# Encoder layer with Hyena, recurrent, attention and expert-choice branches

A Trainium2 kernel in raw Bass, and a series of changes to it. Each change is traced through the code, then its result is given.

The kernel runs one encoder layer over 1024 tokens of width 1024: three mixing branches, a residual norm, a router that picks 128 tokens for each of 16 experts, and a final norm. Each engine has its own program in one block; named semaphores order the engines, and most SBUF buffers are offsets into one hand-laid `arena` whose regions are reused from phase to phase. In the expert phase SP loads twelve weight chunks per expert into `wraw`, ScalarE copies each into the high half of a `wsplit` slot and raises `s_whi`, VectorE (GpSimd for the first four) writes the low half and raises `s_wlo`, and TensorE multiplies and raises `s_wcu`. GpSimd gathers token rows for each expert and scatters the gated results with an accumulating DMA into `acc_dram`, one scatter at a time through `s_sc`. At the end SP loads the sums into `fin`, and VectorE, ScalarE and GpSimd normalise them for the store.

## The inputs

The reference program's inputs, by name, type and shape:

~~~text
x: float32 [1, 1024, 1024]
ln_in_g: float32 [1024]
ln_in_b: float32 [1024]
w_in: float32 [1, 1024, 2336]
hy_conv_w: float32 [1, 3, 768]
hy_conv_b: float32 [1, 768]
hy_ffn_w1: float32 [1, 33, 64]
hy_ffn_b1: float32 [1, 64]
hy_sin_f1: float32 [1, 64]
hy_ffn_w2: float32 [1, 64, 64]
hy_ffn_b2: float32 [1, 64]
hy_sin_f2: float32 [1, 64]
hy_ffn_w3: float32 [1, 64, 1024]
hy_skip: float32 [1, 2, 256]
lru_conv_w: float32 [1, 4, 256]
lru_conv_b: float32 [1, 256]
lru_wa: float32 [1, 2, 4, 64, 64]
lru_ba: float32 [1, 2, 256]
lru_wx: float32 [1, 2, 4, 64, 64]
lru_bx: float32 [1, 2, 256]
lru_lambda: float32 [1, 2, 256]
mla_q_norm_g: float32 [1, 768]
mla_w_uq: float32 [1, 768, 768]
mla_kv_norm_g: float32 [1, 256]
mla_w_ukv: float32 [1, 256, 1024]
group_norm_g: float32 [1, 1024]
w_out: float32 [1, 1024, 1024]
ln_mix_g: float32 [1, 1024]
ln_mix_b: float32 [1, 1024]
router_w: float32 [1, 1024, 16]
exp_w_gate: float32 [1, 16, 1024, 1024]
exp_w_up: float32 [1, 16, 1024, 1024]
exp_w_down: float32 [1, 16, 1024, 1024]
ln_ffn_g: float32 [1, 1024]
ln_ffn_b: float32 [1, 1024]
~~~

## The kernel

This version passes the check below. Parts that the changes do not touch are left out, as marked.

~~~python
import numpy as np
import concourse.bass as bass
from concourse import mybir
from contextlib import ExitStack
F32 = mybir.dt.float32
F32R = mybir.dt.float32r
U32 = mybir.dt.uint32
ALU = mybir.AluOpType
ACT = mybir.ActivationFunctionType
AX = mybir.AxisListType
P = 128
D = 1024
T = 1024
KT = D // P
TT = T // P
HALF = 512
HYW = D // 4
LRW = D // 4
NH, DV, DR = 8, 64, 32
DQ = DV + DR
QL, KVL = 12 * DV, 4 * DV
FFN, POS = 64, 33
NE, CAP = 16, 2 * T // 16
NE2 = 32 + NE
NIN = 3 * HYW + 2 * LRW + QL + KVL + DR
EPS = 1e-5
ALPHA = 2.0 ** 0.25
SCALE = float(DQ) ** -0.5
LRU_C = 8.0
MAGIC = 1.5 * 2.0 ** 23
TWO_PI_HI = 6.28125
TWO_PI_LO = 2.0 * np.pi - 6.28125
PI_IN = 3.1415925
C_HYW, C_HYB, C_LRW, C_LRB = 0, 18, 24, 32
C_BA, C_BX, C_LAM, C_QG, C_KVG = 34, 38, 42, 46, 52
C_GN, C_LG, C_LB, N_PAR = 54, 62, 70, 78
def shape_constants():
# ... lines 38 to 49 left out
    deltas = np.abs(np.linspace(lo, hi, HYW, dtype=f32))
    window = np.exp((-t * deltas[None, :]).astype(np.float64)).astype(f32)
    j = np.arange(HALF)
    w = np.pi * (2 * j + 1) / (2.0 * T)
    fall = np.concatenate([w, np.pi - w])
    n = order[:, None]
    tau = (np.arange(HALF) + 0.5)[:, None]
    inv = 1.0 / T
    rope = 10000.0 ** (-np.arange(0, DR, 2, dtype=f32) / f32(DR))
    rang = (np.arange(T, dtype=f32)[:, None] * rope.astype(f32)[None, :]).astype(np.float64).T
    out = {
        "c_tab": tab, "c_pos": z[order].T, "c_win": window[order],
        "c_fc": np.cos(n * w), "c_fs": np.sin(n * w),
        "c_dc": np.cos(tau * fall), "c_ds": np.sin(tau * fall),
        "c_ic": (np.cos(tau * fall) * inv).T, "c_is": (np.sin(tau * fall) * inv).T,
        "c_rot": rot,
        "c_cos": np.concatenate([np.cos(rang), np.cos(rang)] * (P // DR)),
        "c_sin": np.concatenate([-np.sin(rang), np.sin(rang)] * (P // DR)),
    }
    return {k: np.ascontiguousarray(v, dtype=f32) for k, v in out.items()}
def encoder(nc, A, out):
    ctx = ExitStack()
    with ctx:
        def sem(name):
            return ctx.enter_context(nc.semaphore(name))
        WORDS, ARENA_AT = 53200, 16512
        arena = nc.alloc_sbuf_tensor_at("arena", [P, WORDS], F32, offset=ARENA_AT)
        psum = ctx.enter_context(nc.psum_tensor("psum", [P, 8 * HALF], F32))
        def mem(at, *dims, p0=0, p1=P):
            n = int(np.prod(dims))
            assert at + n <= WORDS
            return shaped(arena[p0:p1, at:at + n], dims)
        def shaped(v, dims):
# ... lines 83 to 88 left out
            return v
        def parts(at, *dims, p1=P):
            n = int(np.prod(dims))
            both = nc.alloc_sbuf_tensor_at(f"split_at_{at}_{dims[-1]}", [P, 2 * n], F32R, offset=ARENA_AT + 4 * at)
            return shaped(both[0:p1, 0:n], dims), shaped(both[0:p1, n:2 * n], dims), shaped(both[0:p1, 0:n].bitcast(F32), dims)
        def bank(b, n=1, p0=0, p1=P):
            return psum[p0:p1, HALF * b:HALF * (b + n)]
        def dram(name, shape):
            return nc.dram_tensor(name, shape, F32, kind="Internal").ap()
# ... lines 98 to 174 left out
        gin, bin_ = mem(9168, D), mem(10192, D)
        gmix, bmix = mem(11216, D), mem(12240, D)
        o_sq = mem(52176, HALF)
        xres, x1t = mem(46032, 2, D), mem(48080, 2, D)
        x1T = [mem(27600, D), mem(52176, D)]
        rw = mem(24528, KT, NE)
        accb = mem(50128, 2, D)
        affT = mem(9168, T // 2, p1=NE2)
        WC, WS = 12, 4
        wraw = mem(28624, WC, 4 * HALF)
        wsplit = [parts(12240 + 4096 * i, 4, HALF) for i in range(WS)]
        xe, xeT, hidT = mem(976, 2, D), parts(3024, KT, CAP), parts(7120, KT, CAP)
        sil, hid, ye = mem(5072, 2, HALF), mem(6096, D), mem(9168, 2, D)
        best, idxs = mem(10192, 4, CAP, p1=NE2), mem(10704, CAP, p1=NE2).bitcast(U32)
        pick = mem(10832, 3, NE)
        gff, bff = mem(28624, D), mem(29648, D)
        fin = mem(16336, TT, D)
        fin_rstd = mem(696, TT)
        s_tab, s_par, s_wint, s_fmat = sem("tables_ld"), sem("params_ld"), sem("window_ld"), sem("filter_mats_ld")
        s_x = [sem(f"x_ld{i}") for i in range(3)]
        s_eps, s_parT, s_parc = sem("eps_set"), sem("params_turned"), sem("params_copied")
        s_fmm, s_arg, s_sin, s_f3 = sem("ffn_psum"), sem("sine_arg"), sem("sine_done"), sem("filter_psum")
        s_hw, s_hab = sem("filter_windowed"), sem("filter_folded")
        s_st, s_sd, s_xn, s_xst, s_xp, s_xT = sem("in_stats"), sem("in_root"), sem("in_normed"), sem("xhat_stored"), sem("x_turned"), sem("xT_done")
        s_dft, s_fodd, s_kf = sem("filter_sums_psum"), sem("filter_odd_copied"), sem("spectra_done")
        s_w = [sem(f"w_in_ld{i}") for i in range(3)]
        s_pj, s_pja, s_pjv = sem("proj_psum"), sem("proj_read_act"), sem("proj_read_dve")
        s_ut, s_uta, s_utv = sem("hyena_turned"), sem("hyena_copied_act"), sem("hyena_copied_dve")
        s_dmat = sem("dft_ld")
        s_fold, s_uf, s_yf, s_yfu = sem("folded"), sem("spectrum_psum"), sem("product_done"), sem("product_used")
        s_inv, s_od, s_z = sem("inverse_psum"), sem("odd_copied"), sem("z_done")
        s_hsd, s_hyn, s_hyT, s_hyc = sem("hyena_root"), sem("hyena_normed"), sem("hyena_back_psum"), sem("hyena_out")
# ... lines 207 to 218 left out
        s_gb, s_rw, s_gff = sem("gains_ld"), sem("router_w_ld"), sem("ffn_gains_ld")
        s_xh = [sem(f"xhat_ld{i}") for i in range(2)]
        s_res, s_mix, s_mixu, s_mst, s_msd, s_x1 = sem("residual"), sem("mix_psum"), sem("mix_read"), sem("mix_stats"), sem("mix_root"), sem("x1_done")
        s_x1st, s_acst, s_acc = [sem(f"x1_stored{i}") for i in range(2)], [sem(f"acc_stored{i}") for i in range(2)], sem("acc_scaled")
        s_x1p, s_x1ta, s_x1tv, s_lg = sem("x1_turned"), sem("x1T_act"), sem("x1T_dve"), sem("logits")
        s_rm, s_re, s_aff, s_afT = sem("router_max"), sem("router_exp"), sem("affinity"), sem("affinity_turned")
        s_topk, s_idxp, s_idxc = sem("topk_done"), sem("idx_turned"), sem("idx_ready")
        s_wc, s_wcu = [sem(f"expert_w_ld{c}") for c in range(WC)], sem("expert_w_used")
        s_ie, s_xe = sem("expert_idx"), [sem(f"xe_gathered{i}") for i in range(2)]
        s_xep, s_xea, s_xev = sem("xe_turned"), sem("xeT_act"), sem("xeT_dve")
        s_whi, s_wlo = sem("expert_w_high"), sem("expert_w_split")
        s_sil, s_hid = sem("silu_done"), sem("hidden_done")
        s_ht, s_hta, s_htv = sem("hid_turned"), sem("hidT_act"), sem("hidT_dve")
        s_yea, s_yev, s_sc = sem("ye_act"), sem("ye_dve"), sem("scattered")
        s_fx, s_out = s_wc[0:TT], sem("out_stored")
        s_fst, s_fsd, s_fg, s_fi, s_fn, s_fo = sem("final_stats"), sem("final_root"), sem("final_gained"), sem("final_inverse"), sem("final_normed"), sem("final_done")
        s_dve, s_act, s_pool = sem("dve_chain"), sem("act_chain"), sem("pool_chain")
        def links(eng, chain):
            count = [0]
            def link(ins):
                count[0] += 1
                ins.then_inc(chain, 1)
                eng.wait_ge(chain, count[0])
            return link
        def tokens(ap):
            return ap.rearrange("(t p) d -> p t d", p=P)
        def rows(ap):
            return ap.rearrange("(k p) n -> p k n", p=P)
        def flat(ap3):
            return ap3.rearrange("p a b -> p (a b)")
        def reverse(m, a, b):
            return u_hy[:, m, T - 1 - a:T - 1 - b:-1]
# ... lines 251 to 254 left out
        PROJ = ([(P * m, P) for m in range(10)] + [(KV0 + P * m, P) for m in range(2)] + [(KR0, DR)]
                + [(CQ0 + P * m, P) for m in range(6)])
        N_HY, I_LR, I_LG, I_KV, I_KR, I_CQ = 6, 6, 8, 10, 12, 13
        CHUNKS = [(256 * c, 256) for c in range(5)] + [(KV0, 256), (KR0, DR)] + [(CQ0 + 256 * c, 256) for c in range(3)]
        LAST = [1, 3, 5, 7, 9, 11, 12, 14, 16, 18]
        def chunk_of(i):
            return min(c for c in range(len(CHUNKS)) if LAST[c] >= i)
        def proj_bank(i):
            return 2 * (i % 2) if i < N_HY else 6 if i < I_LG else 4 + 2 * (i % 2)
        def proj_before(i):
            return max([j for j in range(i) if proj_bank(j) == proj_bank(i)], default=None)
        def dve_reads(i):
            return sum(j not in (I_LG, I_LG + 1, I_KR) for j in range(i + 1))
        def act_read(i):
            if i in (I_KV, I_KV + 1):
                return s_sq, i - I_KV + 1
            return (s_sq, i - I_CQ + 3) if i >= I_CQ else (s_pja, min(i, I_KV) + 1)
        HEADS = [("key", i) for i in range(4)] + [("rope", 0), ("query", 0), ("rope", 1), ("query", 1), ("query", 2), ("query", 3)]
        U_HEAD0 = HEADS.index(("query", 0))
        N_UNIT = NH * TT
        WOUT_AT = [TT * h + qt for h in range(3, 7) for qt in (5, 7)]
        GROUPS_AT = [N_UNIT - 7, N_UNIT - 5, N_UNIT - 3, N_UNIT - 2]
        def heads_bank(u):
            return 4 + 2 * (u % 2)
        def dve_heads(u):
            return sum(kind != "rope" for kind, _ in HEADS[:u + 1])
        block = ctx.enter_context(nc.Block())
        @block.sync
        def _(sp):
# ... lines 284 to 316 left out
            def load_w(c):
                c0, w = CHUNKS[c]
                if c >= 3:
                    sp.wait_ge(s_pj, LAST[c - 3] + 1)
                sp.dma_start(win_w[:, c % 3, :, 0:w], w_in[:, :, c0:c0 + w]).then_inc(s_w[c % 3], 16)
# ... lines 322 to 332 left out
            for dst, name, n_k, d0 in ((wq, "mla_w_uq", 6, 0), (wqr, "mla_w_uq", 6, DV), (wk, "mla_w_ukv", 2, 0), (wv, "mla_w_ukv", 2, DV)):
                w = dst.shape[2] // NH
                for k in range(n_k):
                    src = A[name][0, P * k:P * k + P, :].rearrange("p (h n) -> p h n", h=NH)[:, :, d0:d0 + w]
                    sp.dma_start(dst[:, k, :].rearrange("p (h n) -> p h n", h=NH), src).then_inc(s_mw, 16)
            sp.wait_ge(s_z, 8)
            for dst, name in ((rot, "c_rot"), (cos_t, "c_cos"), (sin_t, "c_sin")):
                sp.dma_start(dst, A[name]).then_inc(s_rope, 16)
            load_w(5)
            sp.wait_ge(s_zero, 1)
# ... lines 343 to 356 left out
            for dst, src in ((gin, A["ln_in_g"]), (bin_, A["ln_in_b"]), (gmix, A["ln_mix_g"][0]), (bmix, A["ln_mix_b"][0])):
                sp.dma_start(dst, src.partition_broadcast(P)).then_inc(s_gb, 16)
            for i in range(2):
                sp.dma_start(xres[:, i, :], xh_tok[:, i, :]).then_inc(s_xh[i], 16)
            sp.wait_ge(s_oT, TT)
            sp.dma_start(rw, rows(A["router_w"][0])).then_inc(s_rw, 16)
            def load_chunk(e, c):
                if c < 8:
                    half, kind, k = c // 4, ("exp_w_gate", "exp_w_up")[c % 4 // 2], c % 2
                else:
                    half, kind, k = c % 2, "exp_w_down", (c - 8) // 2
                w = A[kind][0]
                w = w[e] if isinstance(e, int) else w[bass.ds(e, 1)].rearrange("a k n -> (a k) n")
                src = w[HALF * k:HALF * k + HALF, HALF * half:HALF * half + HALF]
                sp.dma_start(wraw[:, c].rearrange("p (k n) -> p k n", k=4), rows(src)).then_inc(s_wc[c], 16)
# ... lines 372 to 375 left out
                if i + 2 < TT:
                    sp.wait_ge(s_mixu, i + 1)
                    sp.dma_start(xres[:, i % 2, :], xh_tok[:, i + 2, :]).then_inc(s_xh[i % 2], 16)
            sp.wait_ge(s_mix, TT)
            for c in range(1, 8):
                load_chunk(0, c)
            sp.wait_ge(s_lg, TT)
            for i in range(2):
                sp.wait_ge(s_acst[i], 16 * TT // 2)
            for c in range(8, WC):
                load_chunk(0, c)
            with sp.Fori(1, NE) as e:
                for c in range(WC):
                    sp.wait_ge(s_wlo, WC * e + (c + 1 - WC))
                    load_chunk(e, c)
            sp.wait_ge(s_wlo, WC * (NE - 1) + 1)
            for dst, name in ((gff, "ln_ffn_g"), (bff, "ln_ffn_b")):
                sp.dma_start(dst, A[name][0].partition_broadcast(P)).then_inc(s_gff, 16)
            sp.wait_ge(s_sc, 16 * NE)
            for i in range(TT):
                sp.dma_start(fin[:, i, :], acc_tok[:, i, :]).then_inc(s_fx[i], 16)
            for i in range(TT):
                sp.wait_ge(s_fo, i + 1)
                sp.dma_start(out_tok[:, i, :], fin[:, i, :]).then_inc(s_out, 16)
            sp.wait_ge(s_out, 16 * TT)
        @block.gpsimd
        def _(pool):
            link = links(pool, s_pool)
            pool.memset(eps, EPS).then_inc(s_eps, 1)
            for nt in range(8):
                pool.wait_ge(s_hw, nt + 1)
                fwd, bwd = hw[:, nt % 2, 0:HALF], hw[:, nt % 2, HALF:]
                if nt == 0:
                    link(pool.memset(bwd[0:1, :], 0.0))
                pool.tensor_tensor(hf[:, nt, 0, :], fwd, bwd, ALU.add)
                pool.tensor_tensor(hf[:, nt, 1, :], fwd, bwd, ALU.subtract).then_inc(s_hab, 1)
            pool.wait_ge(s_z, 8)
            pool.memset(lruw, 0.0).then_inc(s_zero, 1)
            pool.memset(kr, 0.0).then_inc(s_zero, 1)
            pool.wait_ge(s_gb, 64)
            for i in range(TT):
                res = xres[:, i % 2, :]
                pool.wait_ge(s_xh[i % 2], 16 * (i // 2 + 1))
                link(pool.tensor_tensor(res, res, gin, ALU.mult))
                pool.tensor_tensor(res, res, bin_, ALU.add).then_inc(s_res, 1)
            def gather(e, n):
                copied, col = 2 * e + 2, slice(e, e + 1) if isinstance(e, int) else bass.ds(e, 1)
                pool.tensor_copy(idx_e[:, n:n + 1], idx_t[:, col]).then_inc(s_ie, 1)
                pool.tensor_copy(gate_e[:, n % 2:n % 2 + 1], gate_t[:, col]).then_inc(s_ie, 1)
                pool.wait_ge(s_ie, copied)
                if not isinstance(e, int):
                    pool.tensor_tensor(idle[:, 0:1], eps, eps, ALU.add)
                pool.indirect_dma_start(xe[:, n % 2, :], None, x1_dram,
                                        bass.IndirectOffsetOnAxis(ap=idx_e[:, n:n + 1], axis=0)).then_inc(s_xe[n % 2], 16)
            def finish(e, n, more):
                pool.wait_ge(s_yea, e + 1)
                pool.wait_ge(s_yev, e + 1)
                if more:
                    gather(e + 2, (n + 2) % 4)
                if not (isinstance(e, int) and e == 0):
                    pool.wait_ge(s_sc, 16 * e)
                if not isinstance(e, int):
                    pool.tensor_tensor(idle[:, 1:2], eps, eps, ALU.add)
                pool.indirect_dma_start(acc_dram, bass.IndirectOffsetOnAxis(ap=idx_e[:, n:n + 1], axis=0),
                                        ye[:, n % 2, :], None, compute_op=ALU.add).then_inc(s_sc, 16)
            for c in range(WS):
                _, lo, hi = wsplit[c]
                pool.wait_ge(s_whi, c + 1)
                pool.tensor_tensor(flat(lo), wraw[:, c], flat(hi), ALU.subtract).then_inc(s_wlo, 1)
            for i in range(2):
                pool.wait_ge(s_x1st[i], 16 * TT // 2)
                pool.wait_ge(s_acst[i], 16 * TT // 2)
            pool.wait_ge(s_idxc, 1)
            gather(0, 0)
            gather(1, 1)
            finish(0, 0, True)
            finish(1, 1, True)
            with pool.Fori(0, (NE - 4) // 4) as group:
                for i in range(2, 6):
                    finish(4 * group + i, i % 4, True)
            finish(NE - 2, (NE - 2) % 4, False)
            finish(NE - 1, (NE - 1) % 4, False)
            pool.wait_ge(s_gff, 32)
            for i in range(TT):
                pool.wait_ge(s_fn, i + 1)
                pool.tensor_tensor(fin[:, i, :], fin[:, i, :], bff, ALU.add).then_inc(s_fo, 1)
        @block.scalar
        def _(act):
            link = links(act, s_act)
            a = act.activation
            def sines(layer):
                for j in range(2):
                    act.wait_ge(s_arg, 2 * layer + j + 1)
                    h = slice(HALF * j, HALF * j + HALF)
                    a((h1, h2)[layer][:, h], warg[:, h], ACT.Sin).then_inc(s_sin, 1)
            def in_root(i):
                act.wait_ge(s_st, i + 1)
                a(sd[:, i % 2:i % 2 + 1], mv[:, i % 2, 1:2], ACT.Sqrt, bias=eps).then_inc(s_sd, 1)
            def x_copy(i):
                act.wait_ge(s_xp, i + 1)
                src = bank(4 + 2 * (i % 2), 2)
                for k in range(KT):
                    ins = a(xT[:, k, P * i:P * i + P], src[:, P * k:P * k + P], ACT.Identity,
                            scale=par[:, C_LG + k:C_LG + k + 1], bias=par[:, C_LB + k:C_LB + k + 1])
                ins.then_inc(s_xT, 1)
# ... lines 481 to 496 left out
            for jt in range(4):
                act.wait_ge(s_dft, jt + 1)
                if jt:
                    act.wait_ge(s_kf, 4 * jt)
                a(fodd[:, 0, :], bank(4 * (jt % 2) + 1), ACT.Copy).then_inc(s_fodd, 1)
                a(fodd[:, 1, :], bank(4 * (jt % 2) + 3), ACT.Copy).then_inc(s_fodd, 1)
            def hy_copy(m):
                act.wait_ge(s_ut, 2 * m + 1)
                a(g_hy[:, m // 2, :, 0, P * (m % 2):P * (m % 2) + P],
                  bank(4).rearrange("p (i c) -> p i c", i=4), ACT.Copy).then_inc(s_uta, 1)
            act.wait_ge(s_xst, 16 * TT)
            for m in range(N_HY):
# ... lines 509 to 516 left out
            def odd_copies(o):
                for i in range(4):
                    act.wait_ge(s_inv, 4 * o + i + 1)
                    if i or o:
                        act.wait_ge(s_z, 4 * o + i)
                    a(odd, bank(i)[:, HYW:], ACT.Copy).then_inc(s_od, 1)
            def lr_centre(c):
                act.wait_ge(s_pj, I_LR + c + 1)
                a(xr[:, c, :], bank(6, 2), ACT.Identity, scale=par[:, C_LRW + 4 + c:C_LRW + 5 + c],
                  bias=par[:, C_LRB + c:C_LRB + c + 1]).then_inc(s_pja, 1)
# ... lines 527 to 559 left out
            def squares(i, n):
                act.wait_ge(s_pj, i + 1)
                if n:
                    act.wait_ge(s_ssq, n)
                a(sq, bank(proj_bank(i), 2), ACT.Square).then_inc(s_sq, 1)
            def rms_root(dst, n, k):
                act.wait_ge(s_ssq, n)
                a(dst, bank(2, 2), ACT.Sqrt, scale=1.0 / k, bias=eps).then_inc(s_rsd, 1)
# ... lines 568 to 602 left out
            def head_high(h, part):
                if h >= 2:
                    act.wait_ge(s_qk, TT * (h - 1))
                if part == 0:
                    a(qs[h % 2][0][0:DQ, :], q_at[h // 4][:, h % 4, :], ACT.Copy).then_inc(s_qkh, 1)
                else:
                    a(ks[h % 2][0][0:DV, :], k_at[h // 4][:, h % 4, :], ACT.Copy).then_inc(s_qkh, 1)
            def rotary_high(slot):
                a(ks[slot][0][DV:DQ, :], kr[DV:DQ, :], ACT.Copy).then_inc(s_qkh, 1)
            def probs_copy(n):
                act.wait_ge(s_tr, 2 * n + 1)
                if n >= 2:
                    act.wait_ge(s_pv, n - 1)
                a(pT[:, n % 2, 0:HALF], bank(4), ACT.Copy).then_inc(s_pta, 1)
# ... lines 617 to 629 left out
            for n in range(NH * TT):
# ... lines 631 to 646 left out
                if n in GROUPS_AT:
                    g, c = divmod(GROUPS_AT.index(n), 2)
                    act.wait_ge(s_qkl, 2 * NH + 2)
                    act.wait_ge(s_rb, 3)
                    a((y_hy, y_lru)[g][0][:, c, :], (yT_hy, hs)[g][:, c, :], ACT.Copy).then_inc(s_yh, 1)
            probs_copy(NH * TT - 1)
            def y_copy(t):
                act.wait_ge(s_oT, t + 1)
                o4 = bank(6 + t % 2).rearrange("p (c t) -> p c t", c=4)
                a(y_at[0][0][:, :, P * t:P * t + P], o4[:, 0:2, :], ACT.Copy)
                a(y_at[1][0][:, :, P * t:P * t + P], o4[:, 2:4, :], ACT.Copy).then_inc(s_yh, 1)
            for t in range(TT + 1):
                if t < TT:
                    act.wait_ge(s_ov, NH * TT - TT + t + 1)
                    link(a(o_sq, o_at[:, t, :], ACT.Square, accum_out=ass[:, t:t + 1]))
                    a(asd[:, t:t + 1], ass[:, t:t + 1], ACT.Sqrt, scale=1.0 / (NH * DV), bias=eps).then_inc(s_osd, 1)
                if t:
                    y_copy(t - 1)
            def router_exp(i):
                act.wait_ge(s_rm, i + 1)
                a(aff[:, i % 4, 32 * (i // 4):32 * (i // 4) + NE], bank(6)[:, NE * (i % 2):NE * (i % 2) + NE], ACT.Exp, bias=rmx[:, i % 2:i % 2 + 1],
                  accum_out=rsm[:, i % 2:i % 2 + 1]).then_inc(s_re, 1)
            for i in range(TT + 2):
                if i < TT:
                    act.wait_ge(s_mst, i + 1)
                    a(sd[:, i % 2:i % 2 + 1], mv[:, i % 2, 1:2], ACT.Sqrt, bias=eps).then_inc(s_msd, 1)
                    act.wait_ge(s_x1, i + 1)
                    if i >= 2:
                        act.wait_ge(s_acst[i % 2], 16 * (i // 2))
                    else:
                        act.wait_ge(s_yl, 2)
                    a(accb[:, i % 2, :], x1t[:, i % 2, :], ACT.Copy, scale=ALPHA).then_inc(s_acc, 1)
                    act.wait_ge(s_acc, i + 1)
                    act.dma_start(acc_tok[:, i, :], accb[:, i % 2, :]).then_inc(s_acst[i % 2], 16)
                if 1 <= i <= TT:
                    act.wait_ge(s_x1p, 2 * i - 1)
                    if i >= 3:
                        act.wait_ge(s_lg, i - 2)
                    a(x1T[(i - 1) % 2][:, 0:HALF], bank(4), ACT.Copy).then_inc(s_x1ta, 1)
                if i >= 2:
                    router_exp(i - 2)
            def high(e, c):
                act.wait_ge(s_wc[c], 16 * e + 16)
                if not (isinstance(e, int) and WC * e + c < WS):
                    act.wait_ge(s_wcu, WC * e + (c + 1 - WS))
                a(flat(wsplit[c % WS][0]), wraw[:, c], ACT.Copy).then_inc(s_whi, 1)
            def turned(dst, b, bank_, event, n, done):
                act.wait_ge(event, n)
                a(flat(dst[0])[:, HALF * b:HALF * b + HALF], bank(bank_), ACT.Copy).then_inc(done, 1)
            def expert(e, slot, first, last):
                for c in range(WC):
                    ahead = c + WS - 1
                    if (ahead < WC or not last) and not (first and slot == 0 and ahead < WS):
                        high(e + ahead // WC, ahead % WC)
                    if c in (1, 5):
                        act.wait_ge(s_wcu, WC * e + (c + 1))
                        a(sil[:, c // 4, :], bank(c // 2), ACT.Silu).then_inc(s_sil, 1)
                    if c in (5, 8):
                        turned(hidT, c // 8, 4, s_ht, 2 * e + c // 8 + 1, s_hta)
                    if c in (7, 9) and not last:
                        turned(xeT, c // 9, 5, s_xep, 2 * e + 2 + c // 9 + 1, s_xea)
                    if c == 10:
                        act.wait_ge(s_wcu, WC * e + 11)
                        if not first:
                            act.wait_ge(s_sc, 16 * e - 16)
                        a(ye[:, slot, 0:HALF], bank(6), ACT.Copy, scale=gate_e[:, slot:slot + 1]).then_inc(s_yea, 1)
            for i in range(2):
                act.wait_ge(s_x1st[i], 16 * TT // 2)
            act.wait_ge(s_lg, TT)
            act.wait_ge(s_mixu, TT)
            act.wait_ge(s_x1, TT)
            for c in range(WS):
                high(0, c)
            act.wait_ge(s_idxc, 1)
            for b in range(2):
                turned(xeT, b, 4 + b, s_xep, b + 1, s_xea)
            expert(0, 0, True, False)
# ... lines 724 to 729 left out
            for i in range(TT):
                act.wait_ge(s_fst, i + 1)
                a(sd[:, i % 2:i % 2 + 1], mv[:, i % 2, 1:2], ACT.Sqrt, bias=eps).then_inc(s_fsd, 1)
                act.wait_ge(s_fi, i + 1)
                act.wait_ge(s_fg, i + 1)
                a(fin[:, i, :], fin[:, i, :], ACT.Copy, scale=fin_rstd[:, i:i + 1]).then_inc(s_fn, 1)
        @block.tensor
        def _(pe):
            mm = pe.matmul
            def x_turn(i):
                pe.wait_ge(s_xn, i + 1)
                if i >= 2:
                    pe.wait_ge(s_xT, i - 1)
                for k in range(KT):
                    ins = pe.transpose(bank(4 + 2 * (i % 2), 2)[:, P * k:P * k + P], xr_in[:, i % 3, P * k:P * k + P], ident)
                ins.then_inc(s_xp, 1)
# ... lines 746 to 748 left out
            pe.wait_ge(s_par, 16 * 20)
            pe.transpose(bank(0)[:, 0:N_PAR], prow, ident[0:N_PAR, 0:N_PAR]).then_inc(s_parT, 1)
            pe.transpose(bank(1, p1=FFN)[:, 0:4], frow, ident[0:4, 0:4]).then_inc(s_parT, 1)
            pe.wait_ge(s_parc, 2)
            for j in range(2):
                mm(bank(j, p1=FFN), w1, pos_t[:, HALF * j:HALF * j + HALF], start=True, stop=True).then_inc(s_fmm, 1)
            x_turn(2)
            for j in range(2):
                pe.wait_ge(s_sin, j + 1)
                mm(bank(j, p1=FFN), w2, h1[:, HALF * j:HALF * j + HALF], start=True, stop=True).then_inc(s_fmm, 1)
            x_turn(3)
            for nt in range(8):
# ... lines 761 to 863 left out
            def sum_squares(n, first, last):
                if n == 2 or n == 8:
                    pe.wait_ge(s_rsd, 1 if n == 2 else 2)
                pe.wait_ge(s_sq, n + 1)
                for j in range(2):
                    ins = mm(bank(2 + j), ones, sq[:, HALF * j:HALF * j + HALF], start=first, stop=last)
                ins.then_inc(s_ssq, 1)
# ... lines 871 to 966 left out
            N = NH * TT
# ... lines 968 to 1025 left out
            ins.then_inc(s_afT, 1)
            pe.wait_ge(s_topk, 1)
            for i in range(4):
                ins = pe.transpose(bank(4)[:, NE2 * i:NE2 * i + NE2], best[:, i, :], ident[0:NE2, 0:NE2])
            ins.then_inc(s_idxp, 1)
            def xe_turn(e, slot, b, bank_):
                if b == 0:
                    pe.wait_ge(s_xe[slot], 16 if isinstance(e, int) and e < 2 else 8 * e + (16 if slot == 0 else 8))
                for k in range(4):
                    ins = pe.transpose(bank(bank_)[:, P * k:P * k + P], xe[:, slot, HALF * b + P * k:HALF * b + P * k + P], ident)
                ins.then_inc(s_xep, 1)
            def hid_turn(e, b):
# ... lines 1038 to 1042 left out
                ins.then_inc(s_ht, 1)
            def expert(e, slot, last):
                zero = isinstance(e, int) and e == 0
                for c in range(WC):
                    if c < 8:
                        out_bank, src, k0 = c // 2, xeT, 4 * (c % 2)
                    else:
                        out_bank, src, k0 = 6 + c % 2, hidT, 4 * ((c - 8) // 2)
                    if c == 0:
                        pe.wait_ge(s_xev, 2 * e + 2)
                    if c in (0, 2, 4, 6) and not zero:
                        pe.wait_ge(s_hid, 2 * e + c // 4 - 1)
                    if c in (8, 10):
                        pe.wait_ge(s_htv, 2 * e + c // 10 + 1)
                    if c in (8, 9) and not zero:
                        pe.wait_ge((s_yea, s_yev)[c - 8], e)
                    pe.wait_ge(s_wlo, WC * e + (c + 1))
                    whi, wlo = wsplit[c % WS][0:2]
                    first, last_k = k0 == 0, k0 + 3
                    for k in range(k0, k0 + 4):
                        mm(bank(out_bank), src[0][:, k, :], whi[:, k % 4, :], start=(k == 0), stop=False)
                        mm(bank(out_bank), src[0][:, k, :], wlo[:, k % 4, :], start=False, stop=False)
                        ins = mm(bank(out_bank), src[1][:, k, :], whi[:, k % 4, :], start=False, stop=(k == KT - 1))
                    ins.then_inc(s_wcu, 1)
                    if c == 5:
                        hid_turn(e, 0)
                    if c == 8:
                        hid_turn(e, 1)
                    if c == 7 and not last:
                        if zero:
                            pe.wait_ge(s_xev, 2)
                        xe_turn(e + 1, 1 - slot, 0, 5)
                    if c == 9 and not last:
                        pe.wait_ge(s_xev, 2 * e + 3)
                        xe_turn(e + 1, 1 - slot, 1, 5)
            pe.wait_ge(s_idxc, 1)
            xe_turn(0, 0, 0, 4)
            xe_turn(0, 0, 1, 5)
            expert(0, 0, False)
            expert(1, 1, False)
            with pe.Fori(2, NE - 2, 2) as e:
                expert(e, 0, False)
                expert(e + 1, 1, False)
            expert(NE - 2, 0, False)
            expert(NE - 1, 1, True)
        @block.vector
        def _(v):
            link = links(v, s_dve)
            stt, tt, ts = v.scalar_tensor_tensor, v.tensor_tensor, v.tensor_scalar
            def sine_args(layer):
                for j in range(2):
                    w, n = warg[:, HALF * j:HALF * j + HALF], turns[:, HALF * j:HALF * j + HALF]
                    v.wait_ge(s_fmm, 2 * layer + j + 1)
                    link(ts(w, bank(j, p1=FFN), fpar[:, 2 * layer:2 * layer + 1], fpar[:, 2 * layer + 1:2 * layer + 2], ALU.add, ALU.mult))
                    link(ts(n, w, 1.0 / (2.0 * np.pi), MAGIC, ALU.mult, ALU.add))
                    link(ts(n, n, MAGIC, None, ALU.subtract))
                    link(stt(w, n, -TWO_PI_HI, w, ALU.mult, ALU.add))
                    link(stt(w, n, -TWO_PI_LO, w, ALU.mult, ALU.add))
                    ts(w, w, PI_IN, -PI_IN, ALU.min, ALU.max).then_inc(s_arg, 1)
            def stats(x, st_, mv_):
                v.bn_stats(st_[:, 0:6], x[:, 0:HALF])
                link(v.bn_stats(st_[:, 6:12], x[:, HALF:D]))
                return v.bn_aggr(mv_, st_)
            def norm_rows(x, root, inv, mv_):
                link(v.reciprocal(inv, root))
                return ts(x, x, mv_[:, 0:1], inv, ALU.subtract, ALU.mult)
            def in_norm(i):
                v.wait_ge(s_x[i % 3], 16 * (i // 3 + 1))
                x, b = xr_in[:, i % 3, :], i % 2
                stats(x, st[:, b, :], mv[:, b, :]).then_inc(s_st, 1)
                v.wait_ge(s_sd, i + 1)
                norm_rows(x, sd[:, b:b + 1], rstd[:, b:b + 1], mv[:, b, :]).then_inc(s_xn, 1)
            for i in range(3):
                in_norm(i)
# ... lines 1117 to 1133 left out
            def by_order(ap):
                return ap.rearrange("p (o c) -> p o c", o=2)
            for jt in range(4):
                b0 = 4 * (jt % 2)
                v.wait_ge(s_fodd, 2 * jt + 2)
                for part in range(2):
                    even, oddp = by_order(bank(b0 + 2 * part)), by_order(fodd[:, part, :])
                    tt(kf[:, :, jt, part, :], even, oddp, ALU.add).then_inc(s_kf, 1)
                    if part == 0:
                        tt(kf[:, :, 4 + jt, part, :], even, oddp, ALU.subtract).then_inc(s_kf, 1)
                    else:
                        tt(kf[:, :, 4 + jt, part, :], oddp, even, ALU.subtract).then_inc(s_kf, 1)
            def hy_copy(m):
                v.wait_ge(s_ut, 2 * m + 2)
                v.tensor_copy(g_hy[:, m // 2, :, 1, P * (m % 2):P * (m % 2) + P], bank(5).rearrange("p (i c) -> p i c", i=4)).then_inc(s_utv, 1)
# ... lines 1149 to 1246 left out
            def latent(i, dst, gcol):
                v.wait_ge(*act_read(i))
                ts(dst, bank(proj_bank(i), 2), gcol, None, ALU.mult).then_inc(s_pjv, 1)
# ... lines 1250 to 1274 left out
            def heads_copy(u):
                kind, i = HEADS[u]
                at = (k_at if kind == "key" else q_at)[i // 2]
                v.wait_ge(s_hp, u + 1)
                v.tensor_copy(at[0:DV, (2 * i + 1) % 4, :], bank(heads_bank(u), 2, DV, P)).then_inc(s_hpv, 1)
# ... lines 1280 to 1295 left out
            def rotary_low(slot):
                v.wait_ge(s_qkh, 3 + slot)
                _, lo, hi = ks[slot]
                tt(lo[DV:DQ, :], kr[DV:DQ, :], hi[DV:DQ, :], ALU.subtract).then_inc(s_qkl, 1)
# ... lines 1300 to 1314 left out
            def row_max(n):
                v.wait_ge(s_qk, n + 1)
                link(v.tensor_reduce(mx[:, n % 2:n % 2 + 1], bank(2 * (n % 2), 2), AX.X, ALU.max))
                ts(nm[:, n % 2:n % 2 + 1], mx[:, n % 2:n % 2 + 1], -SCALE, None, ALU.mult).then_inc(s_nm, 1)
            def probs_copy(n):
                v.wait_ge(s_tr, 2 * n + 2)
                if n >= 2:
                    v.wait_ge(s_pv, n - 1)
                v.tensor_copy(pT[:, n % 2, HALF:], bank(5)).then_inc(s_ptv, 1)
            def output(n):
                h, qt = divmod(n, TT)
                v.wait_ge(s_pv, n + 1)
                link(v.reciprocal(rinv[:, n % 2:n % 2 + 1], rsum[:, n % 4:n % 4 + 1]))
                ts(o_at[:, qt, DV * h:DV * h + DV], bank(7)[:, DV * (n % 2):DV * (n % 2) + DV], rinv[:, n % 2:n % 2 + 1], None, ALU.mult).then_inc(s_ov, 1)
            N = NH * TT
# ... lines 1330 to 1353 left out
            def y_copy(t):
                v.wait_ge(s_yh, 4 + t + 1)
                o4 = bank(6 + t % 2).rearrange("p (c t) -> p c t", c=4)
                for half, (_, lo, hi) in enumerate(y_at):
                    ins = tt(lo[:, :, P * t:P * t + P], o4[:, 2 * half:2 * half + 2, :], hi[:, :, P * t:P * t + P], ALU.subtract)
                ins.then_inc(s_yl, 1)
# ... lines 1360 to 1376 left out
            for i in range(TT + 2):
                if i < TT:
# ... lines 1379 to 1382 left out
                    if i >= 2:
                        v.wait_ge(s_x1st[b], 16 * (i // 2))
                        v.wait_ge(s_acc, i - 1)
                        v.wait_ge(s_x1p, 2 * (i - 1))
                    stt(x, xres[:, b, :], ALPHA, bank(2 * b, 2), ALU.mult, ALU.add).then_inc(s_mixu, 1)
                    v.wait_ge(s_mixu, i + 1)
                    stats(x, st[:, b, :], mv[:, b, :]).then_inc(s_mst, 1)
                    v.wait_ge(s_msd, i + 1)
                    link(v.reciprocal(rstd[:, b:b + 1], sd[:, b:b + 1]))
                    link(stt(x, x, mv[:, b, 0:1], gmix, ALU.subtract, ALU.mult))
                    stt(x, x, rstd[:, b:b + 1], bmix, ALU.mult, ALU.add).then_inc(s_x1, 1)
                if 1 <= i <= TT:
                    v.wait_ge(s_x1p, 2 * i)
# ... lines 1396 to 1411 left out
            for i in range(2):
                ins = v.tensor_copy(best[:, 2 + i, ::-1], best[:, i, :])
            ins.then_inc(s_topk, 1)
            v.wait_ge(s_idxp, 1)
            b4 = bank(4)[:, 0:4 * NE2].rearrange("p (i e) -> p i e", i=4)
# ... lines 1417 to 1423 left out
            link(tt(hi_a, hi_a, first, ALU.mult))
            tt(idx_t, hi_a, hi_i, ALU.add).then_inc(s_idxc, 1)
            def low(e, c):
                v.wait_ge(s_whi, WC * e + (c + 1))
                _, lo, hi = wsplit[c % WS]
                tt(flat(lo), wraw[:, c], flat(hi), ALU.subtract).then_inc(s_wlo, 1)
            def turned(dst, b, bank_, high_done, n, done):
                v.wait_ge(high_done, n)
                h = slice(HALF * b, HALF * b + HALF)
                tt(flat(dst[1])[:, h], bank(bank_), flat(dst[2])[:, h], ALU.subtract).then_inc(done, 1)
            def expert(e, slot, first, last):
                for c in range(WC):
                    ahead = c + WS - 1
                    if (ahead < WC or not last) and not (first and slot == 0 and ahead < WS):
                        low(e + ahead // WC, ahead % WC)
                    if c in (3, 7):
                        f = c // 4
                        v.wait_ge(s_sil, 2 * e + f + 1)
                        v.wait_ge(s_wcu, WC * e + (c + 1))
                        tt(hid[:, HALF * f:HALF * f + HALF], sil[:, f, :], bank(c // 2), ALU.mult).then_inc(s_hid, 1)
                    if c in (5, 8):
                        turned(hidT, c // 8, 4, s_hta, 2 * e + c // 8 + 1, s_htv)
                    if c in (7, 9) and not last:
                        turned(xeT, c // 9, 5, s_xea, 2 * e + 2 + c // 9 + 1, s_xev)
                    if c == 11:
                        v.wait_ge(s_wcu, WC * e + WC)
                        if not first:
                            v.wait_ge(s_sc, 16 * e - 16)
                        ts(ye[:, slot, HALF:], bank(7), gate_e[:, slot:slot + 1], None, ALU.mult).then_inc(s_yev, 1)
            v.wait_ge(s_wlo, WS)
            for b in range(2):
                turned(xeT, b, 4 + b, s_xea, b + 1, s_xev)
            expert(0, 0, True, False)
            expert(1, 1, True, False)
            with v.Fori(2, NE - 2, 2) as e:
                expert(e, 0, False, False)
                expert(e + 1, 1, False, False)
            expert(NE - 2, 0, False, False)
            expert(NE - 1, 1, False, True)
            v.wait_ge(s_gff, 32)
            for i in range(TT):
                x, b = fin[:, i, :], i % 2
                v.wait_ge(s_fx[i], 16 * NE + 16)
                stats(x, st[:, b, :], mv[:, b, :]).then_inc(s_fst, 1)
                v.wait_ge(s_fst, i + 1)
                stt(x, x, mv[:, b, 0:1], gff, ALU.subtract, ALU.mult).then_inc(s_fg, 1)
                v.wait_ge(s_fsd, i + 1)
                v.reciprocal(fin_rstd[:, i:i + 1], sd[:, b:b + 1]).then_inc(s_fi, 1)
_INS = ["x", "ln_in_g", "ln_in_b", "w_in", "hy_conv_w", "hy_conv_b", "hy_ffn_w1", "hy_ffn_b1", "hy_sin_f1",
        "hy_ffn_w2", "hy_ffn_b2", "hy_sin_f2", "hy_ffn_w3", "hy_skip", "lru_conv_w", "lru_conv_b", "lru_wa", "lru_ba",
        "lru_wx", "lru_bx", "lru_lambda", "mla_q_norm_g", "mla_w_uq", "mla_kv_norm_g", "mla_w_ukv", "group_norm_g",
        "w_out", "ln_mix_g", "ln_mix_b", "router_w", "exp_w_gate", "exp_w_up", "exp_w_down", "ln_ffn_g", "ln_ffn_b"]
def kernel(**inputs):
    import numpy as _np
    import concourse.bacc as _bacc
    from concourse import mybir as _mybir
    from concourse.bass_utils import run_bass_kernel_spmd as _run
    nc = _bacc.Bacc("TRN2", target_bir_lowering=False, num_devices=1)
    given = {name: _np.ascontiguousarray(inputs[name]) for name in _INS}
    given.update(shape_constants())
    arrays = {f"in_{name}": a for name, a in given.items()}
    aps = {name: nc.dram_tensor(f"in_{name}", a.shape, _mybir.dt.from_np(a.dtype), kind="ExternalInput").ap()
           for name, a in given.items()}
    out = nc.dram_tensor("out_0", (1, T, D), F32, kind="ExternalOutput").ap()
# ... lines 1488 to 1491 left out
~~~

## The check

Each version is built for the chip and then run in the instruction-level simulator with its race detector on. The run must end, and the outputs must be finite and agree with the reference within bounds. A version can fail by a data race (a PSUM bank conflict among them), a semaphore race, a deadlock, NaN or inf, wrong values, a read of memory that it has not written, or a refusal by the build. The simulator fills memory that was never written with NaN and refuses most reads of bytes that still belong to an earlier tile.

## Change 1, to the kernel above

~~~diff
--- before.py
+++ after.py
@@ -187,8 +187,11 @@
         sil, hid, ye = mem(5072, 2, HALF), mem(6096, D), mem(9168, 2, D)
         best, idxs = mem(10192, 4, CAP, p1=NE2), mem(10704, CAP, p1=NE2).bitcast(U32)
         pick = mem(10832, 3, NE)
-        gff, bff = mem(28624, D), mem(29648, D)
-        fin = mem(16336, TT, D)
+        fin = mem(28624, TT, D)
+        gff, bff = mem(36816, D), mem(37840, D)
+        picks = nc.alloc_sbuf_tensor_at("last_picks", [P, T], F32R, offset=ARENA_AT + 4 * 38864)
+        iota = mem(39888, T)
+        yef = parts(40912, D)
         fin_rstd = mem(696, TT)
         s_tab, s_par, s_wint, s_fmat = sem("tables_ld"), sem("params_ld"), sem("window_ld"), sem("filter_mats_ld")
         s_x = [sem(f"x_ld{i}") for i in range(3)]
~~~

The change moves `fin`, `gff` and `bff` to new arena offsets and adds the allocations `picks`, `iota` and `yef`, which nothing uses yet. Two things are to be checked: whether the wait on `s_wlo` before the `gff` and `bff` loads covers the last reads of the `wraw` chunk now beneath them, and whether every access to the `wraw` chunks beneath `fin` ends before `fin` is loaded.

`wraw = mem(28624, WC, 4 * HALF)` holds chunks of 2048 words, so chunk 4 is words 36816 to 38864, exactly the new `gff` and `bff`. For expert 15, SP issues the load of chunk 4 once `s_wlo` is 173. `sp.wait_ge(s_wlo, WC * (NE - 1) + 1)` passes at 181, the split of chunk 0. Chunk 4's load is awaited in `high(15, 4)`, by `s_wc[4]` at 256, and its split is count 185. At 181 only expert 14's load of that chunk, count 240, is known to have landed.

The `gff` DMA therefore writes words that expert 15's weights may still be landing in. Both go through SP's queue, and the Trainium skill's page "DMA: Bandwidth & Descriptors" says a shared queue does not order their writes. The reads in `high(15, 4)` and `low(15, 4)` are unprotected too, but the two writes clash first.

`fin` covers chunks 0 to 3. Its load waits for `s_sc` 256; the last scatter follows `s_yev` 16, hence `s_wcu` 192 and `s_wlo` 192. That place holds; the `gff` load is a data race.

Verdict: it fails with a data race.

Result: the version failed with a data race.

~~~text
RaceCondition: Single-core race (core 0)
WRITE(arena_49) without proper synchronization with prior op WRITE(arena_49) that updates expert_w_ld4 to 256, but this WRITE only waited on expert_w_ld4 >= 240. Both are SDMA packets (numbered per (queue, engine) ring, over the whole run, in the order their producers registered them): prior is packets on HWDGE queue of SP (qSPDynamicHW) engines 0,1,2,3,4,5,6,7,8,9,10,11,12,13,14,15 (#303 on engine 0); current is packets on HWDGE queue of SP (qSPDynamicHW) engines 0,1,2,3,4,5,6,7,8,9,10,11,12,13,14,15 (#311 on engine 0): same ring (engine 0), but no packet from #303 up to (not including) #311  [cut]
[cut]
~~~

## Change 2, to the kernel above

This one passes the check and is taken as given; a later change starts from it.

~~~diff
--- before.py
+++ after.py
@@ -62,7 +62,7 @@
         "c_fc": np.cos(n * w), "c_fs": np.sin(n * w),
         "c_dc": np.cos(tau * fall), "c_ds": np.sin(tau * fall),
         "c_ic": (np.cos(tau * fall) * inv).T, "c_is": (np.sin(tau * fall) * inv).T,
-        "c_rot": rot,
+        "c_rot": rot, "c_iota": np.arange(T)[None, :],
         "c_cos": np.concatenate([np.cos(rang), np.cos(rang)] * (P // DR)),
         "c_sin": np.concatenate([-np.sin(rang), np.sin(rang)] * (P // DR)),
     }
@@ -231,6 +231,7 @@
         s_ht, s_hta, s_htv = sem("hid_turned"), sem("hidT_act"), sem("hidT_dve")
         s_yea, s_yev, s_sc = sem("ye_act"), sem("ye_dve"), sem("scattered")
         s_fx, s_out = s_wc[0:TT], sem("out_stored")
+        s_xf = sem("final_psum")
         s_fst, s_fsd, s_fg, s_fi, s_fn, s_fo = sem("final_stats"), sem("final_root"), sem("final_gained"), sem("final_inverse"), sem("final_normed"), sem("final_done")
         s_dve, s_act, s_pool = sem("dve_chain"), sem("act_chain"), sem("pool_chain")
         def links(eng, chain):
~~~

## Change 3, on top of change 2

~~~diff
--- before.py
+++ after.py
@@ -187,8 +187,11 @@
         sil, hid, ye = mem(5072, 2, HALF), mem(6096, D), mem(9168, 2, D)
         best, idxs = mem(10192, 4, CAP, p1=NE2), mem(10704, CAP, p1=NE2).bitcast(U32)
         pick = mem(10832, 3, NE)
-        gff, bff = mem(28624, D), mem(29648, D)
-        fin = mem(16336, TT, D)
+        fin = mem(28624, TT, D)
+        gff, bff = mem(36816, D), mem(37840, D)
+        picks = nc.alloc_sbuf_tensor_at("last_picks", [P, T], F32R, offset=ARENA_AT + 4 * 38864)
+        iota = mem(39888, T)
+        yef = parts(40912, D)
         fin_rstd = mem(696, TT)
         s_tab, s_par, s_wint, s_fmat = sem("tables_ld"), sem("params_ld"), sem("window_ld"), sem("filter_mats_ld")
         s_x = [sem(f"x_ld{i}") for i in range(3)]
@@ -389,10 +392,11 @@
                 for c in range(WC):
                     sp.wait_ge(s_wlo, WC * e + (c + 1 - WC))
                     load_chunk(e, c)
-            sp.wait_ge(s_wlo, WC * (NE - 1) + 1)
-            for dst, name in ((gff, "ln_ffn_g"), (bff, "ln_ffn_b")):
+            sp.wait_ge(s_wlo, WC * (NE - 1) + 7)
+            for dst, name in ((iota, "c_iota"), (gff, "ln_ffn_g"), (bff, "ln_ffn_b")):
                 sp.dma_start(dst, A[name][0].partition_broadcast(P)).then_inc(s_gff, 16)
-            sp.wait_ge(s_sc, 16 * NE)
+            sp.wait_ge(s_sc, 16 * (NE - 1))
+            sp.wait_ge(s_wlo, WC * (NE - 1) + 8)
             for i in range(TT):
                 sp.dma_start(fin[:, i, :], acc_tok[:, i, :]).then_inc(s_fx[i], 16)
             for i in range(TT):
@@ -455,8 +459,7 @@
                 for i in range(2, 6):
                     finish(4 * group + i, i % 4, True)
             finish(NE - 2, (NE - 2) % 4, False)
-            finish(NE - 1, (NE - 1) % 4, False)
-            pool.wait_ge(s_gff, 32)
+            pool.wait_ge(s_gff, 48)
             for i in range(TT):
                 pool.wait_ge(s_fn, i + 1)
                 pool.tensor_tensor(fin[:, i, :], fin[:, i, :], bff, ALU.add).then_inc(s_fo, 1)
@@ -706,7 +709,11 @@
                         turned(hidT, c // 8, 4, s_ht, 2 * e + c // 8 + 1, s_hta)
                     if c in (7, 9) and not last:
                         turned(xeT, c // 9, 5, s_xep, 2 * e + 2 + c // 9 + 1, s_xea)
-                    if c == 10:
+                    if c >= 10 and last:
+                        act.wait_ge(s_wcu, WC * e + (c + 1))
+                        cols = slice(HALF * (c - 10), HALF * (c - 10) + HALF)
+                        a(yef[0][:, cols], bank(c - 4), ACT.Copy, scale=gate_e[:, slot:slot + 1]).then_inc(s_yea, 1)
+                    elif c == 10:
                         act.wait_ge(s_wcu, WC * e + 11)
                         if not first:
                             act.wait_ge(s_sc, 16 * e - 16)
@@ -1086,6 +1093,21 @@
                 expert(e + 1, 1, False)
             expert(NE - 2, 0, False)
             expert(NE - 1, 1, True)
+            pe.wait_ge(s_topk, 2)
+            for i in range(TT):
+                pe.wait_ge(s_fx[i], 16 * NE + 16)
+                if i >= 4:
+                    pe.wait_ge(s_fg, i - 3)
+                for j in range(2):
+                    if i == 3:
+                        pe.wait_ge(s_yev, NE + 1)
+                    mm(bank(2 * (i % 4) + j), ident, fin[:, i, HALF * j:HALF * j + HALF], start=True, stop=False)
+                for j in range(2):
+                    pe.wait_ge(s_yev, NE + j)
+                    out_, pick_i, cols = bank(2 * (i % 4) + j), picks[:, P * i:P * i + P], slice(HALF * j, HALF * j + HALF)
+                    mm(out_, pick_i, yef[0][:, cols], start=False, stop=False)
+                    ins = mm(out_, pick_i, yef[1][:, cols], start=False, stop=True)
+                ins.then_inc(s_xf, 1)
         @block.vector
         def _(v):
             link = links(v, s_dve)
@@ -1446,7 +1468,15 @@
                         turned(hidT, c // 8, 4, s_hta, 2 * e + c // 8 + 1, s_htv)
                     if c in (7, 9) and not last:
                         turned(xeT, c // 9, 5, s_xea, 2 * e + 2 + c // 9 + 1, s_xev)
-                    if c == 11:
+                    if c == 8 and last:
+                        v.wait_ge(s_gff, 48)
+                        link(v.tensor_copy(idxf_t[:, 0:1], idx_t[:, NE - 1:NE]))
+                        ts(picks[:, :], iota, idxf_t[:, 0:1], None, ALU.is_equal).then_inc(s_topk, 1)
+                    if c >= 10 and last:
+                        v.wait_ge(s_yea, NE - 1 + c - 9)
+                        cols = slice(HALF * (c - 10), HALF * (c - 10) + HALF)
+                        stt(yef[1][:, cols], bank(c - 4), gate_e[:, slot:slot + 1], yef[2][:, cols], ALU.mult, ALU.subtract).then_inc(s_yev, 1)
+                    elif c == 11:
                         v.wait_ge(s_wcu, WC * e + WC)
                         if not first:
                             v.wait_ge(s_sc, 16 * e - 16)
@@ -1461,13 +1491,12 @@
                 expert(e + 1, 1, False, False)
             expert(NE - 2, 0, False, False)
             expert(NE - 1, 1, False, True)
-            v.wait_ge(s_gff, 32)
             for i in range(TT):
-                x, b = fin[:, i, :], i % 2
-                v.wait_ge(s_fx[i], 16 * NE + 16)
+                x, b = bank(2 * (i % 4), 2), i % 2
+                v.wait_ge(s_xf, i + 1)
                 stats(x, st[:, b, :], mv[:, b, :]).then_inc(s_fst, 1)
                 v.wait_ge(s_fst, i + 1)
-                stt(x, x, mv[:, b, 0:1], gff, ALU.subtract, ALU.mult).then_inc(s_fg, 1)
+                stt(fin[:, i, :], x, mv[:, b, 0:1], gff, ALU.subtract, ALU.mult).then_inc(s_fg, 1)
                 v.wait_ge(s_fsd, i + 1)
                 v.reciprocal(fin_rstd[:, i:i + 1], sd[:, b:b + 1]).then_inc(s_fi, 1)
 _INS = ["x", "ln_in_g", "ln_in_b", "w_in", "hy_conv_w", "hy_conv_b", "hy_ffn_w1", "hy_ffn_b1", "hy_sin_f1",
~~~

The change replaces the last expert's scatter with matmuls that add its rows, selected by `picks`, to `fin` in PSUM, where the final norm reads them. Two things are to be checked: whether the `s_wlo` waits protect every `wraw` chunk that `fin`, `gff`, `bff`, `picks`, `iota` and `yef` overlay, and whether each bank's earlier readers finish before the final matmuls write it.

`fin` covers `wraw` chunks 0 to 3, `gff` and `bff` chunk 4, `picks` and `iota` chunk 5, `yef` chunk 6. Each `s_wlo` step follows that chunk's load, `high` and `low`. The three constant loads wait for 187, chunk 6 of expert 15, which `low` reaches at c = 3, before c = 8 blocks on `s_gff`. `picks` is written after `s_gff` 48, and `yef` after `s_wcu` 191, whose matmuls waited for `s_wlo` 191. `fin` waits for 188, so every `s_wc[0:TT]` wait for 256 has passed before `s_fx` reuses those semaphores. All overlays are protected.

Silu reads banks 0 and 2 before `s_sil` 32; the `hid` products read 1 and 3, the second of them after it. VectorE, a strict FIFO, then runs the second hidden `turned`, which follows `s_hta` 32 and raises `s_htv` to 32, freeing bank 4 before TensorE's c = 10. Bank 5 is free at `s_xev` 32, awaited at c = 0. Banks 6 and 7 wait for `s_yev` 17, itself after `s_yea` 17. From i = 4, `s_fg` at i - 3 shows `stt` done with that pair. Every bank is free.

Verdict: it passes the check.

Result: the version passed the check.

## Change 4, on top of change 3

~~~diff
--- before.py
+++ after.py
@@ -1491,12 +1491,13 @@
                 expert(e + 1, 1, False, False)
             expert(NE - 2, 0, False, False)
             expert(NE - 1, 1, False, True)
+            v.wait_ge(s_gff, 32)
             for i in range(TT):
-                x, b = bank(2 * (i % 4), 2), i % 2
-                v.wait_ge(s_xf, i + 1)
+                x, b = fin[:, i, :], i % 2
+                v.wait_ge(s_fx[i], 16 * NE + 16)
                 stats(x, st[:, b, :], mv[:, b, :]).then_inc(s_fst, 1)
                 v.wait_ge(s_fst, i + 1)
-                stt(fin[:, i, :], x, mv[:, b, 0:1], gff, ALU.subtract, ALU.mult).then_inc(s_fg, 1)
+                stt(x, x, mv[:, b, 0:1], gff, ALU.subtract, ALU.mult).then_inc(s_fg, 1)
                 v.wait_ge(s_fsd, i + 1)
                 v.reciprocal(fin_rstd[:, i:i + 1], sd[:, b:b + 1]).then_inc(s_fi, 1)
 _INS = ["x", "ln_in_g", "ln_in_b", "w_in", "hy_conv_w", "hy_conv_b", "hy_ffn_w1", "hy_ffn_b1", "hy_sin_f1",
~~~

The change makes the final norm on the vector engine wait on `s_fx` and work in place on `fin`, instead of waiting on `s_xf` and reading PSUM. Two things are to be checked: whether the rows that `stats` and `stt` read include the last expert's contribution, and whether the tensor engine's reads of `fin[:, i, :]` are ordered before `stt` overwrites it.

In the version it starts from, SP loads `fin` after `sp.wait_ge(s_sc, 16 * (NE - 1))`, that is, after fifteen scatters. Expert 15's rows sit in `yef`, and the `pick_i` matmuls add them in `bank(2 * (i % 4) + j)`. The new `x = fin[:, i, :]` reads SBUF, so the norm lacks the last expert. That makes the values wrong, but values are compared only after the run.

TensorE reads `fin[:, i, HALF * j:HALF * j + HALF]` with `ident` after `s_fx[i]` reaches 272. VectorE's loop now waits for the same 272, then for `s_fst`, which it raises itself, and `stt(x, x, ...)` overwrites the block. Its latest word from TensorE is `s_yea` 17, raised after `s_wcu` 192, the last weight matmul; the `ident` matmuls come later in TensorE's program. At i = 0 nothing in this chain puts the read of `fin[:, 0, 0:512]` before the write.

This is a data race on the first block, met before any comparison. On a chip it would disturb only sums this loop no longer reads; the missing expert would spoil the output.

Verdict: it fails with a data race.

Result: the version failed with a data race.

~~~text
RaceCondition: Single-core race (core 0)
WRITE(arena_49) without proper synchronization with prior op READ(arena_49) which is PE instruction #5441, but this WRITE is only synchronized with PE instructions through #5440.
Prior Instruction I-6853 :  PE Matmult wait:S[expert_w_ld0]>=272 out=[dt.float32@psum_set:[[4096, 128], [1, 512]]] in=[dt.float32@arena_49_set+28624:[[53200, 128], [1, 512]], dt.float32@arena_49_set:[[53200, 128], [1, 128]]] start_tensor_calc=True stop_tensor_calc=False tile_size=(128, 128) tile_position=(0, 0) 
[cut]
~~~
